# A change to a kernel

A Trainium2 kernel in Tile. Each change is traced through the code before it is run; then its result is given, and at the end why.

## The inputs

From the reference program:

~~~python
D_MODEL = 2048
BATCH = 1
SEQ = 128
DEPTH = 1
DEC_BATCH = 1
DEC_SEQ = 512
PAST_LEN = 128
GRID_W = 64
MIX_W = D_MODEL
GROUP_W = MIX_W // 4
POOL_WINDOWS = (2, 4, 8, 16)
POOL_CH = GROUP_W // len(POOL_WINDOWS)
LRU_W = GROUP_W
LRU_BLOCKS = 8
LRU_BLOCK_W = LRU_W // LRU_BLOCKS
LRU_CONV = 4
LRU_C = 8.0
CM_W = GROUP_W
CM_CONV = 31
NA_HEADS = 8
NA_HEAD_DIM = GROUP_W // NA_HEADS
NA_KH = 8
NA_KW = 16
Q_BLOCK = 128
D_FF = ((8 * D_MODEL // 3 + 255) // 256) * 256
N_MOD = 6
P_POOL = 0
P_LRU_X = P_POOL + GROUP_W
P_LRU_G = P_LRU_X + LRU_W
P_CM = P_LRU_G + LRU_W
P_QKV = P_CM + 2 * CM_W
D_IN = P_QKV + 3 * GROUP_W
EPS = 1e-6
NEG_INF = -1e30
kernel_name = 'hybrid_pool_lru_conv_natten_prefix_step'
~~~

The reference program's inputs, by name, type and shape:

~~~text
x_prompt: float32 [1, 128, 2048]
x_sample: float32 [1, 512, 2048]
cache_k: float32 [1, 1, 128, 8, 64]
cache_v: float32 [1, 1, 128, 8, 64]
state_lru: float32 [1, 1, 2, 512]
c: float32 [1, 2048]
c_ctx: float32 [2048]
w_ada: float32 [1, 2048, 12288]
b_ada: float32 [1, 12288]
g_pre_mix: float32 [1, 2048]
g_post_mix: float32 [1, 2048]
g_pre_ffn: float32 [1, 2048]
g_post_ffn: float32 [1, 2048]
w_in: float32 [1, 2048, 4096]
pool_w: float32 [1, 4, 128, 128]
pool_scale: float32 [1, 512]
lru_conv_w: float32 [1, 4, 512]
lru_conv_b: float32 [1, 512]
lru_gate_w: float32 [1, 2, 2, 8, 64, 64]
lru_gate_b: float32 [1, 2, 2, 512]
lru_lambda: float32 [1, 2, 512]
cm_dw_w: float32 [1, 31, 512]
cm_dw_b: float32 [1, 512]
cm_ln_g: float32 [1, 512]
cm_ln_b: float32 [1, 512]
cm_pw_w: float32 [1, 512, 512]
cm_pw_b: float32 [1, 512]
na_rpb: float32 [1, 8, 15, 31]
w_out: float32 [1, 2048, 2048]
ffn_w1: float32 [1, 2048, 5632]
ffn_w3: float32 [1, 2048, 5632]
ffn_w2: float32 [1, 5632, 2048]
~~~

## The kernel

This version passes the check below. Parts that the changes do not touch are left out, as marked.

~~~python
from contextlib import ExitStack
import concourse.bass as bass
import concourse.tile as tile
from concourse import mybir
from concourse._compat import with_exitstack
F32 = mybir.dt.float32
F32R = mybir.dt.float32r
AF = mybir.ActivationFunctionType
ALU = mybir.AluOpType
AX = mybir.AxisListType
P = 128
D = 2048
TP = 128
TS = 512
T = TP + TS
NT = T // P
KD = D // P
KH = 4
NFF = 44
TH = T // 2
KP = KD // 2
CHUNKS = (8, 8, 8, 8, 8, 4)
NC = len(CHUNKS)
XA = 384
# ... lines 25 to 29 left out
V_DWW, V_DWB, V_LNG, V_LNB, V_PWB, V_BADA = 88, 212, 216, 220, 224, 228
NV = 228 + 96
def f32(ap):
    return ap.bitcast(F32)
class Stream:
    def __init__(self, nc, pools, part_pools):
        self.nc, self.pools, self.part_pools = nc, pools, part_pools
# ... lines 37 to 41 left out
        self.raw, self.parts = {}, {}
    def add(self, src, dims, split, where="raw"):
# ... lines 44 to 59 left out
    def load(self):
        while self.loaded < len(self.items):
            src, dims, split, where = self.items[self.loaded]
            pool, most = self.pools[where]
            if self.out[where] >= most:
                return
            t = pool().tile([P, 1024], F32, tag="raw", name=f"raw{self.loaded}")
# ... lines 67 to 70 left out
    def cut_ahead(self, upto):
        while self.cut <= upto and self.cut < len(self.pieces):
            j, half = self.pieces[self.cut]
            if j >= self.loaded:
                return
            src, dims, split, where = self.items[j]
            if split:
# ... lines 78 to 83 left out
                t = self.raw[j][:, half * n:half * n + n]
                hi = pool.tile([P, 512], F32R, tag="hi", name=f"hi{self.cut}")
                lo = pool.tile([P, 512], F32R, tag="lo", name=f"lo{self.cut}")
                self.nc.scalar.copy(hi[:, 0:n], t)
                self.nc.vector.tensor_tensor(out=lo[:, 0:n], in0=t, in1=f32(hi[:, 0:n]), op=ALU.subtract)
                self.parts[self.cut] = (hi, lo, i)
                self.part_out[i] += 1
                if half:
                    self.raw.pop(j)
                    self.out[where] -= 1
            self.cut += 1
    def take(self, hold=0):
        i = self.at
        for j in [j for j in self.parts if j < i - hold]:
            self.part_out[self.parts.pop(j)[2]] -= 1
        for j in [j for j in self.raw if not self.items[j][2] and j < self.pieces[i][0]]:
            self.raw.pop(j)
            self.out[self.items[j][3]] -= 1
        self.load()
        self.cut_ahead(i)
        self.load()
        self.cut_ahead(i + self.ahead)
        self.load()
        self.at += 1
        j, half = self.pieces[i]
        src, dims, split, where = self.items[j]
        if split:
            hi, lo, _ = self.parts[i]
            d = (dims[0] // 2,) + tuple(dims[1:])
            return self.view(hi, d), self.view(lo, d)
        return self.view(self.raw[j], dims)
@with_exitstack
def backbone(ctx: ExitStack, tc: tile.TileContext, a, outs):
    nc = tc.nc
    y_all, o_k, o_v, o_st = outs
    pool = lambda name, bufs=1, **kw: ctx.enter_context(tc.tile_pool(name=name, bufs=bufs, **kw))
    const = pool("const")
    smallp = pool("smallp")
    wctx = ExitStack()
# ... lines 123 to 131 stand in the diff
        return ps.tile([P, 512], F32, tag="b", name=name)
    def mm(out, lhsT, rhs, start, stop):
        nc.tensor.matmul(out=out, lhsT=lhsT, rhs=rhs, start=start, stop=stop)
    vec = const.tile([P, NV], F32, name="vec")
    cst = const.tile([P, P + 96], F32, name="cst")
    ident = cst[:, 0:P]
    ones = const.tile([P, 1], F32, name="ones")
    eps = const.tile([P, 1], F32, name="eps")
    cs = const.tile([P, KD, 32], F32, name="cs")
    S1 = const.tile([P, KD, 2], F32, name="S1")
    H1 = const.tile([P, KD, 2], F32, name="H1")
    S2 = const.tile([P, KD, 2], F32, name="S2")
    H2 = const.tile([P, KD, 2], F32, name="H2")
    gm1 = const.tile([P, 512], F32, name="gm1")
    gm2 = const.tile([P, 512], F32, name="gm2")
    lc = const.tile([P, 2, 8], F32, name="lc")
# ... lines 148 to 158 stand in the diff
        return c.enter_context(tc.tile_pool(name=name, bufs=bufs, **kw)), c
    def small(name):
        return smallp.tile([P, 1], F32, tag="r", name=name, bufs=12)
    def rsqrt_steps(r, v, t):
        nc.scalar.activation(out=r, in_=v, func=AF.Sqrt)
        nc.vector.reciprocal(out=r, in_=r)
        yield
# ... lines 166 to 170 left out
    def rsqrt(r, v, t):
        for _ in rsqrt_steps(r, v, t):
            pass
    def token_sum(b, src, first, last):
        for t in range(NT):
            mm(b[:, t:t + 1], src[:, t * P:(t + 1) * P], ones, first, last)
    def spread(v, name):
        bs = [bank(name + "a"), bank(name + "b")]
        for t in range(NT):
            b, c = (bs[0], t) if t < 3 else (bs[1], t - 3)
            mm(b[:, c * P:(c + 1) * P], v[:, t:t + 1].to_broadcast([P, P]), ident, True, True)
        return bs
    ud = dram.tile([32, P, T], F32, name="ud")
    x2d = dram.tile([NT, P, D], F32, name="x2d")
    gd = dram.tile([2, 2, D], F32, name="gd")
    ggd = dram.tile([NFF // 2, P, 2, T], F32, name="ggd")
# ... lines 187 to 192 left out
    st = Stream(nc, {"raw": (lambda: rawp, 4), "ada": (lambda: pools["ada"], 5)},
                [(lambda: partp, 4), (lambda: pools["part"], Count("n"))])
    w_in, w_out, w1, w3, w2 = a["w_in"], a["w_out"], a["w1"], a["w3"], a["w2"]
    def ada_item(m0, sub, k):
        return (a["w_mod"][m0 // 3, sub, k], (2, 512), False, "ada" if m0 == 0 else "raw")
    def gate_item(m, half, k):
        return (a["w_gate"][m // 3, half, k], (4, 256), False)
# ... lines 200 to 218 left out
    def merge(main, side, upto=None):
        upto = upto or len(main)
# ... lines 221 to 227 left out
    fillers = []
    def advance(n=1):
        for _ in range(n):
# ... lines 231 to 253 left out
    def ada_end(m0, sub, dS, dH, vg, then):
# ... lines 255 to 263 left out
        for m, q0, dst in ((m0, 0, dH), (m0 + 1, 2, dS)):
            bias = vec[:, V_BADA + 16 * m + 4 * sub:V_BADA + 16 * m + 4 * sub + 4].rearrange(
                "p (j b o) -> p j b o", b=2, o=1)
            nc.vector.tensor_tensor(
                out=dst[:, ks, :].rearrange("p (j b) c -> p j b c", b=2),
                in0=pv[:, q0:q0 + 2, :, 0:2], in1=bias.to_broadcast([P, 2, 2, 2]), op=ALU.add)
        nc.vector.tensor_scalar(out=dS[:, ks, :], in0=dS[:, ks, :], scalar1=1.0, scalar2=None, op0=ALU.add)
        nc.vector.tensor_tensor(
            out=dS[:, ks, :], in0=dS[:, ks, :],
            in1=vec[:, vg + 4 * sub:vg + 4 * sub + 4].rearrange("p (k o) -> p k o", o=1).to_broadcast([P, 4, 2]),
            op=ALU.mult)
        if then is not None:
# ... lines 276 to 278 left out
    def gate_steps(m, dst, row):
        def one(k, half):
            cc = slice(half * 256, half * 256 + 256)
            def emit():
                if k == 0:
                    acc_bank[m] = bank(f"gate{m}_{half}")
                if k == KD - 4:
                    rws = [rowp.tile([P, 512], F32, tag="row", name=f"row{m}_{half}_{i}") for i in range(2)]
# ... lines 287 to 291 left out
                for q in range(4):
                    mm(b[32 * q:32 * q + 32, 0:256], cs[:, k, :], g[:, q, :], k == 0, k == KD - 1)
                if k == KD - 1:
                    b = acc_bank.pop(m)
                    rws = acc_bank.pop((m, "rows"))
                    nc.vector.tensor_tensor(out=dst[:, cc], in0=b[:, 0:256], in1=rws[0][:, cc], op=ALU.add)
                    nc.vector.tensor_tensor(out=dst[:, cc], in0=dst[:, cc], in1=rws[1][:, cc], op=ALU.mult)
                    if half:
                        for cond in range(2):
                            nc.gpsimd.dma_start(out=gd[row, cond].rearrange("(q x) -> q x", q=4),
                                                in_=dst[cond:P:32, :])
            return [gate_item(m, half, k)], emit
        return [one(k, half) for half in range(2) for k in range(KD)]
    u = {}
    parts = {}
    ready = {}
    def gemm_b(b0, b1, hi, lo, ks, first, last):
        for kk, k in enumerate(ks):
# ... lines 310 to 318 stand in the diff
        if n >= N_KEPT and n < 32:
            f = order[n][2]
            t = sb(f"u{f}")
            nc.sync.dma_start(out=t, in_=ud[f])
            parts[f] = t
    def first_step(i):
        fs = first_order[2 * i:2 * i + 2]
        def emit(e):
            hi, lo = st.take()
            f = fs[e]
            b0, b1 = bank(f"w{f}a"), bank(f"w{f}b")
            gemm_b(b0, b1, hi[:, 0], lo[:, 0], range(KC0), True, True)
            t = sb(f"u{f}")
            nc.scalar.copy(t[:, 0:XA], b0[:, 0:XA])
            nc.scalar.copy(t[:, XA:T], b1[:, 0:T - XA])
# ... lines 334 to 338 left out
        src = a["w_in"][i * 2:i * 2 + 2, :, 0:KC0, :].rearrange("f p k c -> p f k c")
        def both():
            emit(0)
            emit(1)
        return [(src, (2, KC0, P), True)], both
    def last_step(n):
        kind, i, f = order[n]
        def emit(g):
            if g == 0:
                part_load(n + 1)
                acc_bank["w"] = (bank(f"w{f}a"), bank(f"w{f}b"))
            b0, b1 = acc_bank["w"]
            k0 = KC0 + 6 * g
            hi, lo = st.take()
            gemm_b(b0, b1, hi, lo, range(k0, k0 + 3), g == 0, False)
            advance()
            hi, lo = st.take()
            gemm_b(b0, b1, hi, lo, range(k0 + 3, k0 + 6), False, g == 1)
            if g == 1:
                t = parts.pop(f)
                if kind == "q":
                    o = sb(f"q{i}")
                    nc.vector.tensor_tensor(out=o[:, 0:P], in0=b0[:, 0:P], in1=t[:, 0:P], op=ALU.add)
                    ov = o[:, P:T].rearrange("p (t r c) -> p r t c", t=4, r=8)
                    tv = t[:, P:T].rearrange("p (r t c) -> p r t c", t=4, r=8)
                    nc.vector.tensor_tensor(
                        out=ov[:, 0:4], in0=b0[:, P:XA].rearrange("p (r t c) -> p r t c", t=4, r=4),
                        in1=tv[:, 0:4], op=ALU.add)
                    nc.vector.tensor_tensor(
                        out=ov[:, 4:8], in0=b1[:, 0:T - XA].rearrange("p (r t c) -> p r t c", t=4, r=4),
                        in1=tv[:, 4:8], op=ALU.add)
                    t = o
                else:
                    nc.vector.tensor_tensor(out=t[:, 0:XA], in0=b0[:, 0:XA], in1=t[:, 0:XA], op=ALU.add)
                    nc.vector.tensor_tensor(out=t[:, XA:T], in0=b1[:, 0:T - XA], in1=t[:, XA:T], op=ALU.add)
                    if kind == "cg":
                        nc.scalar.activation(out=t, in_=t, func=AF.Sigmoid)
                u[kind, i] = t
                ready[kind, i] = True
        it = lambda g: [(a["w_in"][31 - n, :, KC0 + 6 * g:KC0 + 6 * g + 6, :], (6, P), True)]
# ... lines 379 to 393 stand in the diff
    def attention():
        raws, combs, vtoks, kvps = {}, {}, {}, {}
        def load_raw(hp):
            r_ = sb(f"rpb{hp}")[:, 0:512].rearrange("p (e x) -> p e x", e=2)
            nc.gpsimd.dma_start(out=r_, in_=a["rpb"][:, 2 * hp:2 * hp + 2, :])
            raws[hp] = r_
        def pre(hp):
            r_ = raws.pop(hp)
            comb = pools["x"].tile([P, 3, 512], F32, tag="comb", name=f"comb{hp}")
            for ty in range(3):
                nc.vector.tensor_tensor(
                    out=comb[:, ty, :].rearrange("p (x j) -> p x j", j=32),
                    in0=r_.rearrange("p e (x j) -> p (e x) j", j=32),
                    in1=mask[:, ty:ty + 1, :].to_broadcast([P, 16, 32]), op=ALU.add)
            combs[hp] = comb
            v = u["v", hp]
            vv = v[:, P:T].rearrange("p (r c) -> p r c", r=8)
            vws = []
            for t in range(4):
                c0, n = cols(t)
                if t % 2 == 0:
                    vw = sb(f"vw{hp}_{t}")
                w_ = vw[:, 256 * (t % 2):256 * (t % 2) + 8 * n]
                nc.scalar.copy(w_.rearrange("p (r c) -> p r c", r=8), vv[:, :, c0:c0 + n])
                vws.append(w_)
# ... lines 419 to 421 left out
            vtok = pools["x"].tile([P, 8, P], F32, tag="vtok", name=f"vtok{hp}", bufs=2)
            kvp = pools["x"].tile([P, 2, P], F32, tag="kvp", name=f"kvp{hp}", bufs=2)
            bs = [bank(f"vt{hp}_{i}") for i in range(3)]
            for t in range(4):
                c0, n = cols(t)
# ... lines 427 to 431 left out
            for t in range(4):
                c0, n = cols(t)
                nc.scalar.copy(vtok[0:4 * n, 2 * t:2 * t + 2, :].rearrange("p g c -> p (g c)"),
                               bs[t // 2][0:4 * n, t % 2 * 256:t % 2 * 256 + 256])
            nc.scalar.copy(kvp.rearrange("p g c -> p (g c)"), bs[2][:, 0:256])
# ... lines 437 to 441 left out
        def score(hp, t):
# ... lines 443 to 445 left out
            for e in range(2):
# ... lines 447 to 449 left out
                else:
                    c0, n = cols(t)
# ... lines 452 to 457 left out
            both = list(zip(pb, prs, s4s))
            if t == 4:
# ... lines 460 to 464 left out
                for b, pr, s4 in both:
                    nc.scalar.activation(out=pr[:, 0:P], in_=b[:, 0:P], func=AF.Exp, scale=0.125,
                                         bias=s4[:, 0:1], accum_out=s4[:, 1:2])
            else:
                c0, w = cols(t)
# ... lines 470 to 481 left out
                for b, pr, s4 in both:
                    nc.scalar.activation(out=pr[:, 0:n], in_=pr[:, 0:n], func=AF.Exp,
                                         bias=s4[:, 0:1], accum_out=s4[:, 1:2])
# ... lines 485 to 489 left out
        def turn(hp, t, prs):
            res = []
            for e in range(2):
# ... lines 493 to 498 left out
                else:
                    c0, w = cols(t)
# ... lines 501 to 558 left out
    def conv():
        for i in range(4):
# ... lines 561 to 567 left out
            side = pools["x"].tile([P, T], F32, tag="side", name=f"side{i}", bufs=2)
            nc.gpsimd.memset(side[:, P:T], 0.0)
            for to, s in ((side, slice(0, P)), (o, slice(P, T))):
                nc.scalar.activation(out=to[:, s], in_=x[:, s], func=AF.Identity, scale=w[:, 15:16],
                                     bias=vec[:, V_DWB + i:V_DWB + i + 1])
            for n, d in enumerate([d for d in range(-15, 16) if d]):
                for s0, m in SEQS:
                    lo_, hi_ = max(0, -d), min(m, m - d)
# ... lines 576 to 579 left out
                    else:
                        t = pools["x"].tile([P, TS], F32, tag="tap", name=f"tap{i}_{n}_{s0}", bufs=4)
                        nc.scalar.activation(out=t[:, 0:m - abs(d)], in_=x[:, si], func=AF.Copy,
                                             scale=w[:, 15 + d:16 + d])
# ... lines 584 to 589 left out
                cm["sum"] = sb("cmsum")
            if i:
                nc.gpsimd.tensor_tensor(out=cm["sum"], in0=cm["sum"] if i > 1 else cm[0], in1=o, op=ALU.add)
    def conformer_end():
# ... lines 594 to 626 left out
        for i in range(4):
            yield
            nc.vector.tensor_tensor(out=cm[i], in0=cm[i], in1=rs, op=ALU.mult)
            nc.scalar.activation(out=cm[i], in_=cm[i], func=AF.Silu, scale=vec[:, V_LNG + i:V_LNG + i + 1],
                                 bias=vec[:, V_LNB + i:V_LNB + i + 1])
        for _ in range(2):
# ... lines 633 to 680 left out
    def lru():
# ... lines 682 to 688 left out
        def gates(d, i):
            for g in range(2):
# ... lines 691 to 695 left out
                for h, s in enumerate(HALF):
                    nc.scalar.activation(out=o[:, s], in_=bs[h][:, 0:s.stop - s.start], func=AF.Sigmoid,
                                         bias=vec[:, V_LGB + idx:V_LGB + idx + 1])
# ... lines 699 to 708 left out
        def scan(d, i):
            a_, b_, m_ = ri.pop((i, 0)), ri.pop((i, 1)), ms_.pop(i)
# ... lines 711 to 728 left out
        for i in range(4):
# ... lines 730 to 736 left out
            for j, d in ((0, -2), (1, -1), (3, 1)):
                for s0, n in SEQS:
                    lo_, hi_ = max(0, -d), min(n, n - d)
# ... lines 740 to 750 left out
        for d in range(2):
# ... lines 752 to 759 left out
            if d == 0:
                while not ready.get(("lg", 3)):
# ... lines 762 to 776 left out
    def mixers():
        pools["x"], c = scope("mixp")
        yield from conv()
        yield from conformer_end()
        c.close()
        pools["x"], c = scope("lrup")
        yield from lru()
        c.close()
        pools["x"], c = scope("attp")
        yield from attention()
        c.close()
# ... lines 788 to 793 left out
    pools["s"], s_ctx = scope("sp", 24)
    pools["ada"], ada_ctx = scope("adap", 5)
    ct = sb("ct")
    nc.scalar.dma_start(out=ct[:, 0:32], in_=a["ct"])
    ctv = ct[:, 0:32].rearrange("p (k o c) -> p k o c", o=1, c=2)
    nc.scalar.activation(out=cs.rearrange("p k (r c) -> p k r c", c=2), in_=ctv.to_broadcast([P, KD, 16, 2]),
                         func=AF.Silu)
    xt = []
    for k in range(KD):
        t = sb(f"xT{k}")
# ... lines 804 to 817 stand in the diff
            h_low(k)
    def norms():
        for k in range(4, KD):
            nc.vector.tensor_tensor(out=xt[k], in0=xt[k], in1=rs1, op=ALU.mult)
            if k % 2:
                yield
# ... lines 824 to 827 left out
    for sub in range(2):
        rest += ada_steps(3, sub, S2, H2, V_GPF)
    later = [x for sub in (2, 3) for x in ada_steps(3, sub, S2, H2, V_GPF)]
    p_c1 = add(merge([x for n in range(32) for x in last_step(n)], rest))
    is_main = [not any(e is y for _, y in rest) for e in p_c1]
    kgroups = []
    for y0 in (Y_CM, Y_LRU, Y_ATT, Y_POOL):
        for h in range(2):
            kgroups.append((y0 + 2 * h, row_of[y0] // 2 + h))
    wbank, mix, gbank = {}, {}, {}
    def wout_step(n, gi, ts):
        y0, kg = kgroups[gi]
        def emit():
            if gi == 0:
# ... lines 842 to 863 stand in the diff
                        nc.vector.tensor_tensor(out=mix[t][:, cc], in0=b, in1=g, op=ALU.mult)
                advance()
        return [(w_out[kg, n], (2, 512), True)], emit
    p_wo = [add([wout_step(0, gi, range(NT)) for gi in range(8)])]
    p_wo.append(add(merge([wout_step(1, gi, range(NT)) for gi in range(8)], later[:16])))
# ... lines 869 to 947 stand in the diff
            mm(o, hi[0][:, j, :], cl[i][:, j, :], False, False)
        for j in range(KP):
            mm(o, lo[0][:, j, :], ch[i][:, j, :], False, j == KP - 1)
# ... lines 951 to 1010 stand in the diff
        if p < NFF // 2:
            r = pools["x"].tile([P, 2, T], F32, tag="graw", name=f"graw{p}", bufs=2)
            nc.gpsimd.dma_start(out=r, in_=ggd[p])
            gh["raw", p] = r
    def g_split(p):
        r = gh.pop(("raw", p))
        for e in range(2):
            f = 2 * p + e
            gh[f] = pools["g"].tile([P, T], F32R, tag="gh", name=f"gh{f}")
            gl[f] = pools["g"].tile([P, T], F32R, tag="gl", name=f"gl{f}")
            nc.scalar.copy(gh[f], r[:, e, :])
            nc.vector.tensor_tensor(out=gl[f], in0=r[:, e, :], in1=f32(gh[f]), op=ALU.subtract)
    def ff2_step(c, n, kg):
        cc = slice(n * 512, n * 512 + 512)
        cf = CHUNKS[c]
        last = c == NC - 1
        by_tile = last and n >= 2
        def evac(t, n):
            b = wbank.pop(t)
            cc = slice(n * 512, n * 512 + 512)
            if c == 0:
                if t not in acc:
                    acc[t] = pools["x"].tile([P, D], F32, tag="acc", name=f"acc{t}", bufs=5)
                nc.scalar.copy(acc[t][:, cc], b)
            else:
                nc.vector.tensor_tensor(out=acc[t][:, cc], in0=b, in1=acc[t][:, cc], op=ALU.add)
            if last:
                jk = pools["x"].tile([P, 512], F32, tag="jk", name=f"jf{n}_{t}")
# ... lines 1039 to 1042 left out
                else:
                    gated[t, n] = tailp.tile([P, 512], F32, tag="gt", name=f"gt{n}_{t}", bufs=4)
# ... lines 1045 to 1047 left out
        def part(t, kk, hi, lo):
            tt = slice(t * P, (t + 1) * P)
            f = F0[c] + kk
            mm(wbank[t], gh[f][:, tt], hi[:, 0, :], kk == 0, False)
            mm(wbank[t], gh[f][:, tt], lo[:, 0, :], False, False)
            mm(wbank[t], gl[f][:, tt], hi[:, 0, :], False, kk == cf - 1)
        def emit():
            for h in range(2):
                kk = 2 * kg + h
# ... lines 1057 to 1059 left out
                hi, lo = st2.take()
# ... lines 1061 to 1095 left out
    def rms_scale(t, n, name, at=0):
# ... lines 1097 to 1101 left out
    def gate_rows(row, cond, to, cols=slice(0, D)):
# ... lines 1103 to 1107 left out
    def decay():
        lam = vec[:, V_LAM:V_LAM + 8]
        z, s_, q_, p_, m_ = (sm[:, i, :] for i in range(5))
# ... lines 1111 to 1134 left out
    b = bank("ss")
    rs1 = sb("rs1")
    st.load()
    for k in range(KD):
        sq = sb(f"sq{k}")
        nc.scalar.activation(out=sq, in_=xt[k], func=AF.Square)
# ... lines 1141 to 1146 left out
    nc.vector.tensor_scalar(out=v1, in0=b[:, 0:NT], scalar1=1.0 / D, scalar2=EPS, op0=ALU.mult, op1=ALU.add)
    rsqrt(r1, v1, w1_)
    for h, b in enumerate(spread(r1, "rs1")):
        nc.scalar.copy(rs1[:, HALF[h]], b[:, 0:HALF[h].stop - HALF[h].start])
    for k in range(4):
        nc.vector.tensor_tensor(out=xt[k], in0=xt[k], in1=rs1, op=ALU.mult)
    run(p_ada0[5:])
    advance(3)
    st.cut_ahead(st.at + 1)
    drain()
    st.ahead = 12
    fillers += [norms(), decay()]
    run(p_c0)
    drain()
    ada_ctx.close()
    fillers += [mixers()]
    pool_f = pooling()
    for e, main in zip(p_c1, is_main):
        e()
        if main:
            advance()
            if ready.get(("v", 3)) and pool_f not in fillers and not ready.get("pool"):
                fillers.append(pool_f)
                ready["pool"] = True
    ready["w_in"] = True
    for i in range(4):
        put_f32(Y_LRU + i, y_lru.pop(i))
    run(p_wo[0][0:4])
    drain()
    for i in range(4):
# ... lines 1177 to 1185 stand in the diff
    run(p_wo[1])
    dgs, x_next = {}, {}
    def x_load(t, n):
        if t < NT:
            x = pools["x"].tile([P, 512], F32, tag="xt", name=f"xm{t}_{n}", bufs=4)
            nc.gpsimd.dma_start(out=x, in_=a["x"][t * P:(t + 1) * P, n * 512:(n + 1) * 512])
            x_next[t, n] = x
    def chain_a(t):
        xp = pools["x"]
        rs = rms_scale(t, 4, f"m{t}")
        for n in range(4):
            cc = slice(n * 512, n * 512 + 512)
            nc.vector.scalar_tensor_tensor(out=mix[t][:, cc], in0=mix[t][:, cc], scalar=rs, in1=x_next.pop((t, n)),
                                           op0=ALU.mult, op1=ALU.add)
            x_load(t + 1, n)
            if n == 1:
                yield
        nc.gpsimd.dma_start(out=x2d[t], in_=mix[t])
        for n in range(4):
            cc = slice(n * 512, n * 512 + 512)
            jk = xp.tile([P, 512], F32, tag="tm", name=f"jm{n}_{t}", bufs=3)
            nc.scalar.activation(out=jk, in_=mix[t][:, cc], func=AF.Square, accum_out=ssq[:, t, 4 + n:5 + n])
        yield
        r2 = rms_scale(t, 4, f"n{t}", 4)
        dg = xp.tile([P, P], F32, tag="dg", name=f"dg{t}", bufs=5)
# ... lines 1211 to 1320 stand in the diff
    pools["g"], g_ctx = scope("gp", 16, side="right")
    st2 = Stream(nc, {"raw": (lambda: raw2, 4)}, [(lambda: part2, 4), (lambda: pools["part"], Count("n"))])
    st = st2
    ff = [add([ff2_step(c, n, kg) for n in range(4) for kg in range(CHUNKS[c] // 2)]) for c in range(NC)]
    st2.ahead = 4
    st2.load()
# ... lines 1327 to 1332 left out
    for c in range(NC - 1):
        todo = list(range(F0[c + 1] // 2, (F0[c + 1] + CHUNKS[c + 1]) // 2)) if c + 1 < NC - 1 else []
        for i, e in enumerate(ff[c]):
            e()
            if todo and i % 3 == 2:
                p = todo.pop(0)
                g_split(p)
                g_load(p + 2)
        for f in range(F0[c], F0[c] + CHUNKS[c]):
            gh.pop(f), gl.pop(f)
    g_ctx.close()
    pools["g"], g_ctx = scope("gq", 4)
# ... lines 1345 to 1347 left out
    tailp, t_ctx = scope("tailp", side="right")
    G2 = tailp.tile([P, 2, D], F32, name="G2")
    for cond in range(2):
        gate_rows(1, cond, G2[:, cond, :])
    x2s = []
    for t in range(NT):
        x = tailp.tile([P, D], F32, name=f"x2_{t}")
        nc.gpsimd.dma_start(out=x, in_=x2d[t])
        x2s.append(x)
    pools["part"], part_ctx = scope("partx2", 4, side="right")
# ... lines 1358 to 1360 left out
    part_ctx.close()
    t_ctx.close()
# ... lines 1363 to 1372 left out
def _constants():
    import numpy as np
    if not _CONST:
# ... lines 1376 to 1382 left out
        for g, w in enumerate(WINDOWS):
            for s0, n in SEQS:
                pos = np.arange(n)
                lo, hi = np.clip(pos - w // 2, 0, n), np.clip(pos - w // 2 + w, 0, n)
# ... lines 1387 to 1389 left out
def _layout(x):
    import numpy as np
    A = {k: np.asarray(v) for k, v in x.items()}
# ... lines 1393 to 1437 left out
def kernel(**inputs):
# ... lines 1439 to 1448 left out
    for i, shape in enumerate(((T, D), (TP, 512), (TP, 512), (2, 512))):
        outs.append(nc.dram_tensor(f"out_{i}_dram", shape, F32, kind="ExternalOutput").ap())
# ... lines 1451 to 1456 left out
~~~

## The check

Each version is built for the chip and then run in the instruction-level simulator with its race detector on. The run must end, and the outputs must be finite and agree with the reference within bounds. A version can fail by a data race, a semaphore race, a deadlock, NaN or inf, wrong values, a read of memory that it has not written, or a refusal by the build. The simulator fills memory that was never written with NaN and refuses most reads of bytes that still belong to an earlier tile. Tile gives a tile its slot at its first write; tiles of one tag take their slots in the order in which the code first writes them, while other ready work may be reordered; a deadlock over slots is found when the kernel is built. The race detector takes semaphore waits and drains, with what follows from them, as order. Queue order serves between TensorE's matmuls and transposes, except in the row-tile case below; on another engine it does not order a compute instruction's write after an earlier compute instruction's read, whatever the distance. It also counts as data races, when nothing orders them, two engines on one PSUM bank and 32-partition quadrant, reads included; two matmuls from different row tiles of one tiling mode into one bank and quadrant; and two Pool instructions in which different Q7 cores both read or both write the same 16 partitions, the cores being counted from each operand's start partition. A wait on an engine's compute instruction covers its earlier compute instructions. Most reads of SBUF or PSUM bytes last written under another tensor's name are refused, padding included.

## Change 1, to the kernel above

~~~diff
--- before.py
+++ after.py
@@ -123,9 +123,9 @@
     rawp = wctx.enter_context(tc.tile_pool(name="rawp", bufs=4))
     partp = wctx.enter_context(tc.tile_pool(name="partp", bufs=4))
     rowp = wctx.enter_context(tc.tile_pool(name="rowp", bufs=2))
-    rhctx, rlctx = ExitStack(), ExitStack()
-    rhp = rhctx.enter_context(tc.tile_pool(name="rhp", bufs=1, side="right"))
-    rlp = rlctx.enter_context(tc.tile_pool(name="rlp", bufs=1, side="right"))
+    wsctx, ractx = ExitStack(), ExitStack()
+    wslots = wsctx.enter_context(tc.tile_pool(name="wslots", bufs=8, side="right"))
+    rap = ractx.enter_context(tc.tile_pool(name="rap", bufs=1, side="right"))
     ps = pool("ps", 8, space=bass.MemoryType.PSUM)
     dram = pool("dram", 1, space=bass.MemoryType.DRAM)
     def bank(name):
@@ -148,11 +148,19 @@
     sm = const.tile([P, 8, 8], F32, name="sm")
     ssq = const.tile([P, NT, 8], F32, name="ssq")
     mask = cst[:, P:P + 96].rearrange("p (t j) -> p t j", t=3)
-    RhG = [rhp.tile([P, 4, T], F32R, name=f"RhG{k}") for k in range(KD // 4)]
-    RlG = [rlp.tile([P, 4, T], F32R, name=f"RlG{k}") for k in range(KD // 4)]
-    Rh = [RhG[k // 4][:, k % 4, :] for k in range(KD)]
-    Rl = [RlG[k // 4][:, k % 4, :] for k in range(KD)]
     HALF = (slice(0, XA), slice(XA, T))
+    RG = [[(rap.tile([P, 4, XA], F32R, name=f"RA{w}{k}") if h == 0 else
+            wslots.tile([P, 4, T - XA], F32R, tag="w", name=f"RB{w}{k}")) for k in range(KD // 4)]
+          for w in "hl" for h in range(2)]
+    Rh = [tuple(RG[h][k // 4][:, k % 4, :] for h in range(2)) for k in range(KD)]
+    Rl = [tuple(RG[2 + h][k // 4][:, k % 4, :] for h in range(2)) for k in range(KD)]
+    tok = lambda r, t: r[0][:, t * P:(t + 1) * P] if t < 3 else r[1][:, (t - 3) * P:(t - 2) * P]
+    def split_r(k, t):
+        for h, s in enumerate(HALF):
+            nc.scalar.copy(Rh[k][h], t[:, s])
+    def low_r(k, t):
+        for h, s in enumerate(HALF):
+            nc.vector.tensor_tensor(out=Rl[k][h], in0=t[:, s], in1=f32(Rh[k][h]), op=ALU.subtract)
     pools = {}
     def scope(name, bufs=1, **kw):
         c = ExitStack()
@@ -310,9 +318,9 @@
             s0, s1 = first and kk == 0, last and kk == len(ks) - 1
             for w, r, x, y in ((hi, Rh, s0, False), (hi, Rl, False, False), (lo, Rh, False, s1)):
                 if b0 is not None:
-                    mm(b0[:, 0:XA], w[:, kk, :], r[k][:, 0:XA], x, y)
+                    mm(b0[:, 0:XA], w[:, kk, :], r[k][0], x, y)
                 if b1 is not None:
-                    mm(b1[:, 0:T - XA], w[:, kk, :], r[k][:, XA:T], x, y)
+                    mm(b1[:, 0:T - XA], w[:, kk, :], r[k][1], x, y)
     def sb(name):
         return pools["s"].tile([P, T], F32, tag="s", name=name)
     def part_load(n):
@@ -379,15 +387,15 @@
         return [(it(0), lambda: emit(0)), (it(1), lambda: emit(1))]
     def put_y(k, b0, b1, func, bias, scale):
         tmp = sb(f"y{k}")
-        for b, s in ((b0, HALF[0]), (b1, HALF[1])):
+        for h, (b, s) in enumerate(((b0, HALF[0]), (b1, HALF[1]))):
             n = s.stop - s.start
             kw = {} if bias is None else {"bias": bias}
-            nc.scalar.activation(out=Rh[k][:, s], in_=b[:, 0:n], func=func, scale=scale, **kw)
+            nc.scalar.activation(out=Rh[k][h], in_=b[:, 0:n], func=func, scale=scale, **kw)
             nc.scalar.activation(out=tmp[:, s], in_=b[:, 0:n], func=func, scale=scale, **kw)
-        nc.vector.tensor_tensor(out=Rl[k], in0=tmp, in1=f32(Rh[k]), op=ALU.subtract)
+        low_r(k, tmp)
     def put_f32(k, t):
-        nc.scalar.copy(Rh[k], t)
-        nc.vector.tensor_tensor(out=Rl[k], in0=t, in1=f32(Rh[k]), op=ALU.subtract)
+        split_r(k, t)
+        low_r(k, t)
     Y_CM, Y_POOL, Y_ATT, Y_LRU = 0, 4, 8, 12
     row_of = {Y_POOL: 0, Y_LRU: 4, Y_CM: 8, Y_ATT: 12}
     y_att, y_lru = {}, {}
@@ -804,14 +812,14 @@
         nc.sync.dma_start(out=t, in_=a["xT"][k])
         xt.append(t)
     def h_low(k):
-        nc.vector.tensor_tensor(out=Rl[k], in0=xt[k], in1=f32(Rh[k]), op=ALU.subtract)
+        low_r(k, xt[k])
         xt[k] = None
     def h_make(k):
         t = xt[k]
         for cond, s in ((0, slice(0, TP)), (1, slice(TP, T))):
             nc.vector.tensor_scalar(out=t[:, s], in0=t[:, s], scalar1=S1[:, k, cond:cond + 1],
                                     scalar2=H1[:, k, cond:cond + 1], op0=ALU.mult, op1=ALU.add)
-        nc.scalar.copy(Rh[k], t)
+        split_r(k, t)
         if k % 4:
             h_low(k - 1)
         if k % 4 == 3:
@@ -842,22 +850,22 @@
                 for t in ts:
                     wbank[t] = bank(f"wo{n}_{t}")
             if gi == 5 and 0 in ts:
-                gbank["G"] = pools["x"].tile([P, 512], F32, tag="g0", name=f"g0_{n}")
+                gbank["G"] = pools["y"].tile([P, 512], F32, tag="g0", name=f"g0_{n}")
                 gate_rows(0, 0, gbank["G"], slice(n * 512, n * 512 + 512))
             for kk in range(2):
                 hi, lo = st.take()
                 k = y0 + kk
                 s0, s1 = gi == 0 and kk == 0, gi == 7 and kk == 1
                 for t in ts:
-                    tt = slice(t * P, (t + 1) * P)
-                    mm(wbank[t], Rh[k][:, tt], hi[:, 0, :], s0, False)
-                    mm(wbank[t], Rh[k][:, tt], lo[:, 0, :], False, False)
-                    mm(wbank[t], Rl[k][:, tt], hi[:, 0, :], False, s1)
+                    mm(wbank[t], tok(Rh[k], t), hi[:, 0, :], s0, False)
+                    mm(wbank[t], tok(Rh[k], t), lo[:, 0, :], False, False)
+                    mm(wbank[t], tok(Rl[k], t), hi[:, 0, :], False, s1)
                     if s1:
                         b = wbank.pop(t)
                         cc = slice(n * 512, n * 512 + 512)
                         if t not in mix:
-                            mix[t] = pools["x"].tile([P, D], F32, tag="mix", name=f"mix{t}", bufs=5)
+                            mix[t] = pools["y" if t < 2 else "x"].tile([P, D], F32, tag="mix", name=f"mix{t}",
+                                                                       bufs=2 if t < 2 else 3)
                         jk = pools["x"].tile([P, 512], F32, tag="tm", name=f"jk{n}_{t}", bufs=3)
                         nc.scalar.activation(out=jk, in_=b, func=AF.Square, accum_out=ssq[:, t, n:n + 1])
                         g = gbank.pop("G") if t == 0 else gbank[1][:, cc]
@@ -869,79 +877,87 @@
     p_wo.append(add(merge([wout_step(n, gi, (0, 1, 2)) for n in (2, 3) for gi in range(8)], later[16:])))
     p_wo.append(add([wout_step(n, gi, (3, 4)) for n in (2, 3) for gi in range(8)]))
     NP = 7
-    TOKENS = (((0, 0), (1, 1), ALU.add), ((0, 1), (1, 1), ALU.subtract), ((0, 0), None, None),
-              ((1, 0), (0, 0), ALU.subtract), ((0, 0), (0, 1), ALU.add), ((1, 1), None, None),
-              ((1, 0), (1, 1), ALU.add))
-    WEIGHTS = (((0, 0), (1, 1), ALU.add, False), ((1, 0), (1, 1), ALU.add, False), ((0, 1), (1, 1), ALU.subtract, False),
-               ((0, 1), (0, 0), ALU.add, True), ((1, 1), None, None, True), ((1, 0), (0, 0), ALU.subtract, True),
-               ((0, 0), None, None, True))
-    BLOCKS = ((0, 0), (1, 1), (1, 0), (0, 1))
-    ch, cl, hal = [None] * NP, [None] * NP, [None, None]
+    ch, cl = [None] * NP, [None] * NP
+    A = {}
     units = [(p, wh) for p in range(NFF // 2) for wh in range(2)]
     raw, half, held, cs_, bk = {}, {}, {}, {}, {}
-    N_W, N_HI = 5, 3
-    room = {"w": 0, "hi": 0, "plain": 0, "most": 2, "extra": []}
+    room = [[lambda: wslots, 8], [lambda: pools["w"], 0]]
+    def slot(name, dt=F32):
+        for i, r in enumerate(room):
+            if r[1] > 0:
+                r[1] -= 1
+                return r[0]().tile([P, KP, P], dt, tag="w", name=name), i
+        raise AssertionError("no slot for " + name)
+    def give(got):
+        room[got[1]][1] += 1
+    def left():
+        return sum(r[1] for r in room)
+    EARLY = 2
+    steps = [(u_, i) for u_ in range(EARLY) for i in range(2)]
+    steps += [(u_, i) for u_ in range(len(units)) for i in range(2 if u_ < EARLY else 0, NP)]
+    B11, B21, B12, B22 = (0, 0), (1, 0), (0, 1), (1, 1)
+    loads, later_loads = [], []
+    for u_ in range(len(units)):
+        for kf in (B11, B21, B12, B22):
+            loads.append((u_, kf, False))
+    loads[2:2] = [(1, B11, True), (1, B21, True)]
     at = {"load": 0}
-    def slot(name, dt=F32, tag="w", own=False):
-        if dt == F32 and room["extra"] and not own:
-            return room["extra"].pop(0), "extra"
-        most = N_W if tag == "w" else N_HI
-        if room[tag] >= most or (dt == F32 and room["plain"] >= room["most"]):
-            return None
-        room[tag] += 1
-        room["plain"] += dt == F32
-        return pools["w"].tile([P, KP, P], dt, tag=tag, name=name, bufs=most), ("plain" if dt == F32 else tag)
-    def give(got):
-        if got[1] == "extra":
-            room["extra"].append(got[0])
-        elif got[1] == "plain":
-            room["plain"] -= 1
-            room["w"] -= 1
+    def load_weights(spare, until=None):
+        while at["load"] < len(loads) and left() > spare and until not in raw:
+            u_, kf, early = loads[at["load"]]
+            p, wh = units[u_]
+            got = slot(f"B{kf[0] + 1}{kf[1] + 1}_{wh}_{p}_{int(early)}")
+            nc.sync.dma_start(out=got[0], in_=(w1 if wh == 0 else w3)[p, kf[0], kf[1]])
+            raw[u_, kf, early] = got
+            at["load"] += 1
+    def block(u_, kf, early=False):
+        if (u_, kf, early) not in raw:
+            load_weights(0, (u_, kf, early))
+        return raw[u_, kf, early]
+    def minus(out, x, y):
+        nc.vector.tensor_tensor(out=out[0], in0=x[0], in1=y[0], op=ALU.subtract)
+    def weight_sum(s):
+        u_, i = steps[s]
+        early = 0 < u_ < EARLY and i < 2
+        keep = False
+        if i == 0:
+            t, keep = block(u_, B11, early), not early
+        elif i == 1:
+            t, keep = block(u_, B21, early), not early
+        elif i == 2:
+            b22 = block(u_, B22)
+            t1, t4 = block(u_, B11), block(u_, B21)
+            minus(t1, block(u_, B12), t1)
+            t2 = raw[u_, "t2", False] = slot(f"t2_{u_}")
+            minus(t2, b22, t1)
+            minus(t4, t2, t4)
+            t = raw.pop((u_, B21, False))
+        elif i == 3:
+            t = raw.pop((u_, B11, False))
+        elif i == 4:
+            t = raw.pop((u_, B12, False))
+            minus(t, raw[u_, B22, False], t)
+        elif i == 5:
+            t = raw.pop((u_, "t2", False))
         else:
-            room[got[1]] -= 1
-    def load_weights(upto=None):
-        while at["load"] < min(4 * len(units), upto or 9999):
-            if upto is None and len(room["extra"]) + min(room["most"] - room["plain"], N_W - room["w"]) < 2:
-                return
-            u_, b_ = divmod(at["load"], 4)
-            p, wh = units[u_]
-            kf = BLOCKS[b_]
-            got = slot(f"B{kf[0] + 1}{kf[1] + 1}_{wh}_{p}", own=upto is not None and kf[1] == 0)
-            assert got is not None, "no room for a block"
-            nc.sync.dma_start(out=got[0], in_=(w1 if wh == 0 else w3)[p, kf[0], kf[1]])
-            raw[u_, kf] = got
-            at["load"] += 1
-    def weight_sum(s):
-        u_, i = divmod(s, NP)
-        x, y, op, last = WEIGHTS[i]
-        for kf in (x, y):
-            if kf is not None and (u_, kf) not in raw:
-                load_weights()
-                assert (u_, kf) in raw, ("no room for a block", s, room, list(raw))
-        bx = raw[u_, x]
-        t = bx
-        if y is not None:
-            if not last:
-                t = slot(f"t{i}_{u_}")
-                assert t is not None, "no room for a sum"
-            nc.vector.tensor_tensor(out=t[0], in0=bx[0], in1=raw[u_, y][0], op=op)
-        if last:
-            raw.pop((u_, x))
-        hi = slot(f"hi{i}_{u_}", F32R, "hi")
+            t = raw.pop((u_, B22, False))
+        if early:
+            raw.pop((u_, (B11, B21)[i], True))
+        hi = slot(f"hi{i}_{u_}", F32R)
         nc.scalar.copy(hi[0], t[0])
-        half[s] = (t, hi)
+        half[s] = (t, keep, hi)
     def weight_low(s):
-        t, hi = half.pop(s)
-        u_, i = divmod(s, NP)
+        t, keep, hi = half.pop(s)
+        u_, i = steps[s]
         lo = slot(f"lo{i}_{u_}", F32R)
-        assert lo is not None, "no room for a part"
         nc.vector.tensor_tensor(out=lo[0], in0=t[0], in1=f32(hi[0]), op=ALU.subtract)
-        give(t)
+        if not keep:
+            give(t)
         held[s] = (hi, lo)
     def product(s):
-        u_, i = divmod(s, NP)
+        u_, i = steps[s]
         hi, lo = held.pop(s)
-        b = bk[u_, i] = bank(f"m{i}_{u_}")
+        b = bk[s] = bank(f"m{i}_{u_}")
         o = b[:, 0:TH]
         for j in range(KP):
             mm(o, hi[0][:, j, :], ch[i][:, j, :], j == 0, False)
@@ -951,60 +967,79 @@
         give(lo)
         give(hi)
     def gather(s):
-        u_, i = divmod(s, NP)
+        u_, i = steps[s]
         p, wh = units[u_]
+        if wh not in cs_:
+            cs_[wh] = cs_["tile"][:, wh]
         c = cs_[wh]
         c11, c12, c21, c22 = c[:, 0, 0:TH], c[:, 1, 0:TH], c[:, 0, TH:T], c[:, 1, TH:T]
-        b = bk.pop((u_, i))[:, 0:TH]
-        def plus(o):
-            nc.vector.tensor_tensor(out=o, in0=b, in1=o, op=ALU.add)
-        def minus(o):
-            nc.vector.scalar_tensor_tensor(out=o, in0=b, scalar=-1.0, in1=o, op0=ALU.mult, op1=ALU.add)
+        second = c[:, :, TH:T]
+        b = bk.pop(s)[:, 0:TH]
+        both = b.rearrange("p (o t) -> p o t", o=1).to_broadcast([P, 2, TH])
+        def plus(o, x):
+            nc.vector.tensor_tensor(out=o, in0=x, in1=o, op=ALU.add)
         if i == 0:
-            nc.scalar.copy(c22, b)
             nc.scalar.copy(c11, b)
+            nc.scalar.copy(c12, b)
         elif i == 1:
-            plus(c11)
+            plus(c11, b)
         elif i == 2:
-            nc.scalar.copy(c12, b)
-            plus(c22)
+            nc.vector.scalar_tensor_tensor(out=c21, in0=b, scalar=-1.0, in1=c12, op0=ALU.mult, op1=ALU.add)
         elif i == 3:
-            plus(c22)
+            plus(c12, b)
+            nc.scalar.copy(c22, c12)
         elif i == 4:
-            plus(c12)
-            minus(c11)
+            plus(second, both)
         elif i == 5:
-            plus(c11)
-            nc.scalar.copy(c21, b)
+            plus(c[:, 1, :].rearrange("p (o t) -> p o t", o=2), both)
+            plus(c21, b)
         else:
-            plus(c21)
-            minus(c22)
+            plus(c12, b)
             if wh == 0:
                 nc.scalar.activation(out=c, in_=c, func=AF.Silu)
             else:
                 nc.vector.tensor_tensor(out=c, in0=c, in1=cs_[0], op=ALU.mult)
                 nc.gpsimd.dma_start(out=ggd[p], in_=c)
+    def token_slot(name, dt=F32R, where=None):
+        return pools[where or "c"].tile([P, KP, TH], dt, tag="c", name=name)
+    QS = [slice(2 * q, 2 * q + 2) for q in range(4)]
+    def token_parts(i, src, before=None):
+        for q in range(5):
+            if q < 4:
+                if before is not None:
+                    before(q)
+                nc.scalar.copy(ch[i][:, QS[q], :], src(q))
+            if q:
+                nc.vector.tensor_tensor(out=cl[i][:, QS[q - 1], :], in0=src(q - 1), in1=f32(ch[i])[:, QS[q - 1], :],
+                                        op=ALU.subtract)
+            if q % 2:
+                yield
+    def token_op(out, x, y, op):
+        return lambda q: nc.vector.tensor_tensor(out=out[:, QS[q], :], in0=x[:, QS[q], :], in1=y[:, QS[q], :], op=op)
     def token_sums(i):
-        x, y, op = TOKENS[i]
-        blk = lambda q, t, k: hal[t][:, 4 * q + k:4 * q + 4:2, :]
-        srcs = []
-        for q in range(4):
-            qs = slice(2 * q, 2 * q + 2)
-            src, got = blk(q, *x), None
-            if y is not None:
-                got = slot(f"ts{i}_{q}")
-                v = got[0].rearrange("p a b -> p (a b)")[:, 0:2 * TH].rearrange("p (a b) -> p a b", a=2)
-                nc.vector.tensor_tensor(out=v, in0=src, in1=blk(q, *y), op=op)
-                src = v
-            nc.scalar.copy(ch[i][:, qs, :], src)
-            srcs.append((qs, src, got))
-            if q:
-                token_low(i, *srcs[q - 1])
-        token_low(i, *srcs[3])
-    def token_low(i, qs, src, got):
-        nc.vector.tensor_tensor(out=cl[i][:, qs, :], in0=src, in1=f32(ch[i])[:, qs, :], op=ALU.subtract)
-        if got is not None:
-            give(got)
+        a11, a12, a21, a22 = (A.get(k) for k in ((0, 0), (0, 1), (1, 0), (1, 1)))
+        if i == 6:
+            s4 = [slot(f"s4_{q}") for q in range(4)]
+            v = [g[0].rearrange("p a b -> p (a b)")[:, 0:2 * TH].rearrange("p (a b) -> p a b", a=2) for g in s4]
+            for q in range(4):
+                nc.vector.tensor_tensor(out=v[q], in0=a12[:, QS[q], :], in1=a22[:, QS[q], :], op=ALU.subtract)
+            ch[i], cl[i] = token_slot("ch6", where="c1"), token_slot("cl6", where="c2")
+            for _ in token_parts(i, lambda q: v[q]):
+                pass
+            for g in s4:
+                give(g)
+            return
+        src, before = {2: (a22, None), 3: (a22, token_op(a22, a21, a22, ALU.add)),
+                       4: (a21, token_op(a21, a11, a21, ALU.subtract)),
+                       5: (a22, token_op(a22, a22, a11, ALU.subtract))}[i]
+        w = ("c2", "c1") if i == 5 else ("c3", "c3")
+        if i == 5:
+            for q in range(4):
+                before(q)
+            before = None
+        ch[i], cl[i] = token_slot(f"ch{i}", where=w[0]), token_slot(f"cl{i}", where=w[1])
+        for _ in token_parts(i, lambda q: src[:, QS[q], :], before):
+            pass
     gh, gl, acc, late, gated = {}, {}, {}, [], {}
     F0 = [sum(CHUNKS[:c]) for c in range(NC)]
     def g_load(p):
@@ -1177,9 +1212,10 @@
         put_f32(Y_ATT + i, y_att.pop(i))
     s_ctx.close()
     pools["x"], x_ctx = scope("xp")
+    pools["y"], y_ctx = scope("yp")
     pools["part"], part_ctx = scope("partx", 3)
     more["n"] = 3
-    G = pools["x"].tile([P, D], F32, tag="G", name="G")
+    G = pools["y"].tile([P, D], F32, tag="G", name="G")
     gate_rows(0, 1, G)
     gbank[1] = G
     run(p_wo[0][4:])
@@ -1211,110 +1247,93 @@
         nc.vector.tensor_scalar(out=dg, in0=ident, scalar1=r2, scalar2=None, op0=ALU.mult)
         dgs[t] = dg
         yield
-    def chain_b(t):
+    def chain_b(t, h=None):
         cond = 0 if t == 0 else 1
-        xp = pools["x"]
-        dg = dgs.pop(t)
-        tt = slice(t * P, (t + 1) * P)
+        dg = dgs[t]
+        halves = [x for x in range(2) if t * P < (x + 1) * TH and (t + 1) * P > x * TH]
+        h = halves[0] if h is None else h
+        lo_, hi_ = max(t * P, h * TH), min((t + 1) * P, (h + 1) * TH)
+        n = hi_ - lo_
         for kq in range(4):
-            b = bank(f"tp{t}_{kq}")
+            b = bank(f"tp{t}_{h}_{kq}")
             for j in range(4):
                 k = 4 * kq + j
-                mm(b[:, j * P:(j + 1) * P], mix[t][:, k * P:(k + 1) * P], dg, True, True)
+                mm(b[:, j * P:j * P + n], mix[t][:, k * P:(k + 1) * P], dg[:, lo_ - t * P:hi_ - t * P], True, True)
             for j in range(4):
                 k = 4 * kq + j
-                for h in range(2):
-                    lo_, hi_ = max(t * P, h * TH), min((t + 1) * P, (h + 1) * TH)
-                    if lo_ < hi_:
-                        nc.scalar.activation(out=hal[h][:, k, lo_ - h * TH:hi_ - h * TH],
-                                             in_=b[:, j * P + lo_ - t * P:j * P + hi_ - t * P], func=AF.Identity,
-                                             scale=S2[:, k, cond:cond + 1], bias=H2[:, k, cond:cond + 1])
-            yield
-    def chains_a(ts):
-        for t in ts:
-            yield from chain_a(t)
-    def chains_ab():
-        for kind, t in ((0, 3), (1, 0), (1, 1), (0, 4), (1, 2), (1, 3), (1, 4)):
-            yield from (chain_b if kind else chain_a)(t)
+                o = A[h, k % 2][:, k // 2, lo_ - h * TH:hi_ - h * TH]
+                if j % 2:
+                    nc.vector.tensor_scalar(out=o, in0=b[:, j * P:j * P + n], scalar1=S2[:, k, cond:cond + 1],
+                                            scalar2=H2[:, k, cond:cond + 1], op0=ALU.mult, op1=ALU.add)
+                else:
+                    nc.scalar.activation(out=o, in_=b[:, j * P:j * P + n], func=AF.Identity,
+                                         scale=S2[:, k, cond:cond + 1], bias=H2[:, k, cond:cond + 1])
+            yield
+    def idle(n):
+        for _ in range(n):
+            yield
+    def one_by_one(*gens):
+        for g in gens:
+            yield from g
     for n in range(4):
         x_load(0, n)
     run(p_wo[2])
     drain()
-    fillers.append(chains_a((0, 1, 2)))
+    ractx.close()
+    pools["c1"], c1_ctx = scope("c1", 4, side="right")
+    A[0, 0], A[0, 1] = (token_slot(f"a1{k + 1}", F32, "c1") for k in range(2))
+    ch[0], cl[0] = token_slot("ch0", where="c1"), token_slot("cl0", where="c1")
+    fillers.append(one_by_one(chain_a(0), chain_a(1), chain_b(0), chain_a(2), chain_b(1), idle(1), chain_b(2, 0),
+                              token_parts(0, lambda q: A[0, 0][:, QS[q], :])))
     run(p_wo[3])
     drain()
-    rlctx.close()
-    rhctx.close()
-    h1p, h1_ctx = scope("h1p", side="right")
-    hal[1] = h1p.tile([P, KD, TH], F32, name="hb")
-    h0p, h0_ctx = scope("h0p", side="right")
-    hal[0] = h0p.tile([P, KD, TH], F32, name="ha")
-    fillers.append(chains_ab())
+    part_ctx.close()
+    y_ctx.close()
+    pools["c2"], c2_ctx = scope("c2", 4, side="right")
+    A[1, 0], A[1, 1] = (token_slot(f"a2{k + 1}", F32, "c2") for k in range(2))
+    ch[1], cl[1] = token_slot("ch1", where="c2"), token_slot("cl1", where="c2")
+    def first_weights():
+        load_weights(6)
+        yield from idle(6)
+        for s_ in range(2):
+            weight_sum(s_)
+            yield
+            weight_low(s_)
+            yield
+    fillers.append(one_by_one(chain_a(3), chain_a(4), chain_b(2, 1), token_parts(1, lambda q: A[0, 1][:, QS[q], :]),
+                              idle(4), chain_b(3), idle(2), chain_b(4)))
+    fillers.append(first_weights())
     for e in p_g2:
         e()
         advance()
     drain()
-    part_ctx.close()
     x_ctx.close()
     wctx.close()
-    cpool, c_ctx = scope("cpool")
-    for i in range(NP - 2):
-        ch[i] = cpool.tile([P, KP, TH], F32R, name=f"ch{i}")
-        cl[i] = cpool.tile([P, KP, TH], F32R, name=f"cl{i}")
-    pools["w"], w_ctx = scope("wp")
-    cs_[0] = pools["w"].tile([P, 2, T], F32, name="c0")
-    ex, ex_ctx = scope("ex")
-    room["extra"] = [ex.tile([P, KP, P], F32, name=f"ex{i}") for i in range(5)]
-    n = NP * len(units)
+    pools["c3"], c3_ctx = scope("c3", 7)
+    pools["w"], w_ctx = scope("wp", 3)
+    room[1][1] = 3
+    cs_["tile"] = pools["c3"].tile([P, 2, 2, T], F32, tag="c", name="cs")
+    n = len(steps)
     def up(s_):
         if s_ + 2 < n:
+            u_, i = steps[s_ + 2]
+            if ch[i] is None:
+                token_sums(i)
             weight_sum(s_ + 2)
         if s_:
             gather(s_ - 1)
         if s_ + 2 < n:
             weight_low(s_ + 2)
         product(s_)
-    load_weights(4)
-    token_sums(0)
-    weight_sum(0)
-    weight_low(0)
-    token_sums(1)
-    weight_sum(1)
-    weight_low(1)
-    for s_ in range(NP):
-        i = s_ + 2
-        if i == 5:
-            h0_ctx.close()
-            c5, c5_ctx = scope("c5", side="right")
-            ch[5] = c5.tile([P, KP, TH], F32R, name="ch5")
-            cl[5] = c5.tile([P, KP, TH], F32R, name="cl5")
-        if i == 6:
-            assert len(room["extra"]) == 5
-            room["extra"], room["most"] = [], 3
-            ex_ctx.close()
-            c6, c6_ctx = scope("c6")
-            ch[6] = c6.tile([P, KP, TH], F32R, name="ch6")
-            cl[6] = c6.tile([P, KP, TH], F32R, name="cl6")
-        if i < NP:
-            token_sums(i)
-        if i == 6:
-            room["most"] = 2
-            hv = hal[1].rearrange("p a b -> p (a b)")
-            cs_[1] = hv[:, 0:2 * T].rearrange("p (a b) -> p a b", a=2)
-            room["extra"] = [hv[:, 2 * T + x * KP * P:2 * T + (x + 1) * KP * P].rearrange("p (a b) -> p a b", a=KP)
-                             for x in range(3)]
+    for s_ in range(n):
         up(s_)
-        if i >= 6:
-            load_weights()
-    for s_ in range(NP, n):
-        up(s_)
-        load_weights()
+        load_weights(4 if s_ < NP * EARLY else 3)
     gather(n - 1)
-    c6_ctx.close()
     w_ctx.close()
-    c_ctx.close()
-    c5_ctx.close()
-    h1_ctx.close()
+    c3_ctx.close()
+    c2_ctx.close()
+    c1_ctx.close()
+    wsctx.close()
     raw2, raw2_ctx = scope("raw2", 4)
     part2, part2_ctx = scope("part2", 4)
     pools["x"], f_ctx = scope("fp")
~~~

### Trace

1. Hunks, in order.
- Pools: `rhp`/`rlp` become `wslots` (8 bufs, right) and `rap` (bufs 1, right).
- `RG`: `RA*` is [P,4,384] in `rap`, and `RB*` is [P,4,256] under tag "w" in `wslots`. `Rh[k]` and `Rl[k]` become pairs. `tok`, `split_r` and `low_r` are new.
- `gemm_b`, `put_y`, `put_f32`, `h_low`, `h_make`: indexed by half.
- `wout_step`: `g0`, `mix0` and `mix1` go to pool "y"; `mix2..4` stay in "x" with bufs=3.
- The FF1 product scheme, its slot accounting, `gather` and the token sums are rewritten. `G` moves to "y".
- `chain_b` works per half and splits its evacuation over ScalarE and VectorE. Closing and opening of pools is reordered (`c1`, `c2`, `c3`, `wp`).

2. The R tiles. The comprehension order is (h,0),(h,1),(l,0),(l,1), so `RG[h]` and `RG[2 + h]` select the right lists. There are 4+4 `RB` tiles in 8 slots, each 4·256·4 = 4096 B, equal to [P,8,128] fp32. For t=3, `tok` gives `r[1][:, 0:128]`, which is global columns 384..511, as `HALF[1]` writes them. For t=2 it gives `r[0][:, 256:384]`. `split_r` and `low_r` cover both halves of each k. This closes.

3. Is a half of R freed too early? `ractx.close()` follows `run(p_wo[2])`. After that only `p_wo[3]` with ts (3, 4) reads R, and it reads `r[1]`, in `wslots`. First use of `wslots` for weights is `first_weights`, appended after `p_wo[3]` and `drain()`. This closes.

4. Pool "y". It holds `G`, `g0`, `mix0` and `mix1`. `p_wo[0][0:4]` runs before "y" exists, but those are gi 0..3, and "y" is touched only at gi 5 and gi 7. At `y_ctx.close()` `p_wo[3]` and the filler with `chain_b(0)` and `chain_b(1)` have been drained. `mix2` stays in "x" for `chain_b(2, 1)`. The left order is x, y, part and they close part, y, x. The right order is `wslots`, `rap`, then `c1`, `c2`, closing c2, c1, `wsctx`. Both are stacks.

5. Does p_g2 need `pools["part"]` after its close? `gate_item` has split False, so `cut_ahead` cuts nothing for it, and the last split piece belongs to `p_wo[3]`. The line that builds `p_g2` is left out; `gate_steps` returns only `gate_item`s.

6. `chain_b` by hand, TH=320. t=0: halves [0], n=128. t=2: halves [0,1]; h=0 gives 256..320, n=64, `dg[:, 0:64]`, destination 256:320. h=1 gives 320..384, `dg[:, 64:128]`, destination 0:64. t=3 goes to h=1, 64:192; t=4 to 192:320. Each A tile is full for all `k // 2` before it is read: `token_parts(0)` comes after `chain_b(2, 0)`, `token_parts(1)` reads `A[0, 1]`, also full. S2 and H2 are needed during `p_wo[3]`; `later[16:]` is merged into `p_wo[2]`, which is run and drained first.

7. Could the two evacuating engines collide in one bank? At j=0 ScalarE reads bank b and at j=1 VectorE reads it. The Trainium skill's PSUM page makes two engines on one bank and quadrant an error, reads included. Both accesses are to one tile, and Tile's bank tracking serializes two engines within one tensor, so a semaphore orders them. Each `gather` bank is read by only one of the two, ScalarE at i=0 and VectorE at i=1 to 6. This closes. Every j has start=True on disjoint columns, and nothing accumulates.

8. Algebra. Weights: i0 B11; i1 B21; i2 T2−B21, where T1=B12−B11 and T2=B22−T1; i3 T1; i4 B22−B12; i5 T2; i6 B22. Tokens: a11; a12; a22; S1=a21+a22; S3=a11−a21; S2=S1−a11; S4=a12−S2. `token_op` overwrites a22 at i=3, after i=2 has read it; a21 at i=4, after i=3; a22 again at i=5. S4 reads it last. With products P0..P6, `gather` does the following.
- c11 = P0+P1.
- c21 = P0−P2, then +P4, +P5.
- c12 = P0+P3, then +P5, +P6.
- c22 = P0+P3, then +P4, +P5.

Check of c22: a11B11+S1T1+S3(B22−B12)+S2T2 is Winograd's form of a21B12+a22B22. c21 takes −a22(T2−B21), which is also the form. All agree. `c12` at i=2 still holds P0, since i=3 comes later in each unit. `second` and `c[:, 1, :].rearrange` are [P,2,320], as is `both`; one input is PSUM, one SBUF, which is legal.

9. Early steps: (0,0),(0,1),(1,0),(1,1), then unit 0's i=2..6, then unit 1's. Unit 1 accumulates in `cs_[1]`, unit 0 in `cs_[0]`, separate quarters of the tile. Unit 1's last gather multiplies by `cs_[0]` before unit 2 rewrites it at i=0. Early copies are loaded under key True and popped; B11 and B21 of unit 1 are loaded again for i=2.

10. Slots. `load_weights(6)` takes 2 of 8, leaving 6; two hi/lo pairs leave 2. `wp` adds 3: 5.
- up(0): early B11 4, hi 3, lo 2, give 3, product 5, load 4.
- up(1): 3, 2, 3, 5, load B12 4.
- up(2): B22 3, t2 2, hi 1, lo 0, give 1, product 3.
- up(3): 2, 1, 2, 4. up(4) and up(5) end 5, load, 4.
- up(6): `s4` takes 4, leaving 0, then gives back 4; hi 3, lo 2, give 3, product 5, load 4.
- up(7): B22 3, t2 2, hi 1, lo 0, ends 3.
- up(12), up(13): B kept, ends 4 each, no load.
- up(14), spare 3: B22 3, t2 2, 1, 0, give 1, product 3. up(15) to up(18) load four blocks, ending 3 each. up(19), up(20) end 3. up(21): t2 2, hi 1, lo 0, ends 3, as up(14) did.

The cycle repeats without reaching the `AssertionError`. The low point of 0 is met after the last request.

11. Tag "c" slots, each 10240 B. c3: ch2, cl2, ch3, cl3, ch4, cl4, `cs` is 7 of 7. c1 starts with a11, a12, ch0, cl0. cl5 needs a11 dead: its last read is the i=5 `before` loop, run first. ch6 needs a12 dead: its last read is the `s4` loop, run first. c2 starts with a21, a22, ch1, cl1; ch5 follows a21's last read at i=4; cl6 follows a22's last read in the `s4` loop. No tile waits on one that comes after it, so no slot cycle. The name "cs" also exists in `const`; `w{f}a` and `u{f}` are already used twice in the passing code, in distinct tiles, so a repeated name alone is accepted.

12. Space during FF1, in bytes. Printed const and small tiles come to about 9792. c3 is 71680, wp 12288, right side 32768+2·40960=114688. Sum 208448. The earlier w_out phase: 9792+16384+16384+4096+81920+68096+12288=208960, under the same hidden constants, and it fits. The new w_out phase has the same sum. The p_g2 phase: 9792+36864+41472+114688=202816. All fit.

13. In-place weight sums. `minus(t1, ...)` overwrites B11 after `weight_low` of i=0 has been emitted; these are tracked tile accesses, so the write waits for the ScalarE and VectorE reads. The sync DMA into a reused slot waits likewise. `gpsimd.dma_start(out=ggd[p], in_=c)` is held against unit 3's i=0 writes the same way.

14. Weighing. No fault was found. The riskiest new accesses are cl5 and ch6 into the slots of a11 and a12, closed by the `before(q)` loop and the `s4` loop standing ahead of the allocation. Remaining doubt lies in omitted lines that might still use `Rh` as one tensor, and in rounding of the longer sums. The forecast is a pass.

Verdict before the run: it passes the check (chance of passing: 83 in 100).

### Result

The version passed the check. It also gave the right result on a Trainium2 chip.

## Why change 1 passed

A near version deadlocked:

~~~text
DeadlockException: Deadlock detected!
Tile cl5_10139 (needed by I-10144, InstTensorTensor from kernel.py::1013) is waiting for a slot of tag 'c' of pool 'c1' (bufs=4); all of that tag's slots are held by a11_8913, a12_8914, ch0_8915, cl0_8916.
If the tiles on a line above must be live at the same time, raise bufs= for their tag or give some of them another tag.
  line 1466, in kernel: with tile.TileContext(nc) as tc:
~~~

From that version to this one:

~~~diff
--- before.py
+++ after.py
@@ -1034,4 +1034,8 @@
                        5: (a22, token_op(a22, a22, a11, ALU.subtract))}[i]
         w = ("c2", "c1") if i == 5 else ("c3", "c3")
+        if i == 5:
+            for q in range(4):
+                before(q)
+            before = None
         ch[i], cl[i] = token_slot(f"ch{i}", where=w[0]), token_slot(f"cl{i}", where=w[1])
         for _ in token_parts(i, lambda q: src[:, QS[q], :], before):
~~~

The tightest place is `cl5`. Pool `c1` has four slots, and a11, a12, ch0 and cl0 fill them. ch0 and cl0 serve every later unit, and a12 is still read by the `s4` loop at i=6, so `cl5` can only take a11's slot. a11 is last read by `token_op(a22, a22, a11, ALU.subtract)`.

The passing version runs `before(q)` for all four q, sets `before = None`, and only then enters `token_parts`, so no a11 read stands behind the first write of `cl5`.

The near version passed `before` into `token_parts`. There q=0 runs `before(0)` and copies to ch5. Then q=1 runs `before(1)`, copies again, and writes `cl[i][:, QS[0], :]`, the first write of `cl5`. `before(2)` and `before(3)`, both reading a11, stand behind it. `cl5` waits for a11's release, and that release waits for reads behind `cl5`. The message names `cl5_10139`, needed by an InstTensorTensor, tag 'c' of pool 'c1' with bufs=4, and the same four holders.

The rule comes from the code and the message: a tile takes its slot at its first write, so where an engine keeps the written order, no read of the tile it replaces may stand behind that write on the same engine.

The trace in hindsight. The forecast was right, and step 11 decided it: it matched `cl5` to a11's slot and named the `before` loop "run first", the exact line the near version lacks.

Step 9 is false in "separate quarters of the tile": `cs_["tile"]` is [P, 2, 2, T] and `cs_[wh]` is `[:, wh]`, so each is one of two halves; the two still do not overlap.

The recount agrees on step 10's slot walk and step 12's sums 208448, 208960 and 202816.

Step 5 rests partly on the left-out line that builds `p_g2`. The pass and the correct chip result settle step 14's doubts over omitted uses of `Rh` and over rounding.

To carry over. When a new tile is to inherit the slot of a full pool's dying tile and the engines keep the written order, list every read and write of the dying tile in emitted order, interleaved generator steps included, and check that none of them stands behind the new tile's first write on the same engine or depends on work behind it.
